# A change to a kernel

A Trainium2 kernel in raw Bass. Each change is traced through the code before it is run; then its result is given, and at the end why.

## The inputs

From the reference program:

~~~python
D_MODEL = 1024
BATCH = 1
SEQ = 2048
DEPTH = 1
HEAD_DIM = 64
NSA_HEADS = 8
NSA_KV_GROUPS = 2
NSA_GROUP_SIZE = NSA_HEADS // NSA_KV_GROUPS
CMP_BLOCK = 32
CMP_STRIDE = 16
CMP_HIDDEN = 128
SEL_BLOCK = 64
SEL_TOPK = 8
WINDOW = 512
NSA_Q_BLOCK = 64
FORCED_SCORE = 1e9
DIFF_HEADS = 4
DIFF_Q_BLOCK = 128
MOE_GROUPS = 4
EXPERTS_PER_GROUP = 4
N_EXPERTS = MOE_GROUPS * EXPERTS_PER_GROUP
MOE_TOPK = 2
EXPERT_FF = D_MODEL // 8
RMS_EPS = 1e-6
SUBLN_EPS = 1e-5
NEG_INF = -1e30
N_ALIBI_HEADS = NSA_HEADS + DIFF_HEADS
NSA_Q_COLS = NSA_HEADS * HEAD_DIM
NSA_KV_COLS = NSA_KV_GROUPS * HEAD_DIM
NSA_GATE_COLS = 3 * NSA_HEADS
DIFF_QK_COLS = DIFF_HEADS * 2 * HEAD_DIM
DIFF_V_COLS = DIFF_HEADS * 2 * HEAD_DIM
IN_COLS = NSA_Q_COLS + 6 * NSA_KV_COLS + NSA_GATE_COLS + 2 * DIFF_QK_COLS + DIFF_V_COLS + 2 * D_MODEL
kernel_name = 'hybrid_nsa_diffattn_hier_moe'
_drawn_inputs = setup_inputs
def setup_inputs(seed: int = 0) -> dict:
    key = jax.random.key(seed)
    ks = jax.random.split(key, 24)
    D, L, HD = D_MODEL, DEPTH, HEAD_DIM
    def nrm(k, shape, scale):
        return jax.random.normal(k, shape, jnp.float32) * scale
    def gain(k, shape):
        return 1.0 + 0.02 * jax.random.normal(k, shape, jnp.float32)
    return {
        'x': nrm(ks[0], (BATCH, SEQ, D), 1.0),
        'norm1_g': gain(ks[1], (L, D)),
        'w_in': nrm(ks[2], (L, D, IN_COLS), D ** -0.5),
        'cmp_pe': nrm(ks[3], (L, 2, CMP_BLOCK, HD), 0.02),
        'cmp_w1': nrm(ks[4], (L, 2, CMP_BLOCK * HD, CMP_HIDDEN), (CMP_BLOCK * HD) ** -0.5),
        'cmp_b1': nrm(ks[5], (L, 2, CMP_HIDDEN), 0.02),
        'cmp_w2': nrm(ks[6], (L, 2, CMP_HIDDEN, HD), CMP_HIDDEN ** -0.5),
        'cmp_b2': nrm(ks[7], (L, 2, HD), 0.02),
        'diff_lambda': nrm(ks[8], (L, 4, HD), 0.1),
        'diff_subln_g': gain(ks[9], (L, 2 * HD)),
        'w_branch_a': nrm(ks[10], (L, NSA_HEADS * HD, D), (NSA_HEADS * HD) ** -0.5),
        'w_branch_b': nrm(ks[11], (L, DIFF_HEADS * 2 * HD, D), (DIFF_HEADS * 2 * HD) ** -0.5),
        'w_out': nrm(ks[12], (L, D, D), D ** -0.5),
        'norm2_g': gain(ks[13], (L, D)),
        'router_grp_w': nrm(ks[14], (L, D, MOE_GROUPS), D ** -0.5),
        'router_grp_b': nrm(ks[15], (L, MOE_GROUPS), 0.01),
        'router_exp_w': nrm(ks[16], (L, D, MOE_GROUPS, EXPERTS_PER_GROUP), D ** -0.5),
        'router_exp_b': nrm(ks[17], (L, MOE_GROUPS, EXPERTS_PER_GROUP), 0.01),
        'exp_w_gate': nrm(ks[18], (L, N_EXPERTS, D, EXPERT_FF), D ** -0.5),
        'exp_w_up': nrm(ks[19], (L, N_EXPERTS, D, EXPERT_FF), D ** -0.5),
        'exp_w_down': nrm(ks[20], (L, N_EXPERTS, EXPERT_FF, D), EXPERT_FF ** -0.5),
        'final_norm_g': gain(ks[21], (D,)),
    }
def setup_inputs(seed=0):
    import zlib
    import numpy as np
    out = dict(_drawn_inputs(seed))
    spreads = {}
    factors = {'cmp_pe': 22.096,
     'cmp_b1': 8.0,
     'cmp_b2': 5.906,
     'diff_subln_g': 3.529,
     'router_grp_b': 64.0,
     'router_exp_b': 21.008,
     'final_norm_g': 7.514,
     'norm2_g': 3.836}
    for name, (base, spread) in spreads.items():
        noise = np.random.default_rng([zlib.crc32(name.encode()), seed]).standard_normal(out[name].shape)
        drawn = base * np.exp(spread * noise) if base else spread * noise
        out[name] = __import__('jax').numpy.asarray(drawn.astype(out[name].dtype))
    for name, factor in factors.items():
        out[name] = (out[name] * factor).astype(out[name].dtype)
    return out
~~~

## The kernel

This version passes the check below. Parts that the changes do not touch are left out, as marked.

~~~python
from contextlib import contextmanager
import numpy as np
from concourse.alu_op_type import AluOpType
D = 1024
T = 2048
P = 128
HD = 64
DT = D // P
NT = T // P
NCH = T // 512
NSA_HEADS, GROUPS, PAIRS = 8, 2, 4
DIFF_HEADS = 4
N_ALIBI = NSA_HEADS + DIFF_HEADS
CMP_BLOCK, CMP_STRIDE, CMP_HIDDEN = 32, 16, 128
NCMP = (T - CMP_BLOCK) // CMP_STRIDE + 1
SEL_BLOCK, SEL_TOPK, WINDOW = 64, 8, 512
NBLK = T // SEL_BLOCK
# ... lines 18 to 41 left out
def norm_and_v_projection(nc, d, ident, half, xnT, sums, w, w_in, spilled, v_stored):
# ... lines 43 to 49 left out
    with ExitStack() as ctx:
# ... lines 51 to 140 left out
        def _(dve):
# ... lines 142 to 162 left out
            def weights():
# ... lines 164 to 182 left out
            weights()
# ... lines 184 to 205 left out
        def _(act):
            for q in range(HALF):
# ... lines 208 to 212 left out
                nc.scalar.activation(out_of(q)[:, 0, 0:HC], pv[7 * q % RING][:, 0:HC], ACT.Copy).then_inc(kept_first, 1)
        @block.tensor
        def _(pe):
            def turn(m):
# ... lines 217 to 219 left out
                for dt in range(DT):
                    mm = nc.tensor.transpose(tr[dt // 4][:, dt % 4, :], xs[:, m % 2, dt * P:(dt + 1) * P], ident[:])
                mm.then_inc(tr_ready, 1)
            def product(q, i):
# ... lines 224 to 226 left out
                tokens, weights = ((b11, a11), (b21, a12), (t2, s2), (t1, s1), (t3, s3), (b22, s4), (t4, a22))[i]
# ... lines 228 to 246 left out
                for k in range(HK):
                    mm = nc.tensor.matmul(pv[n % RING][:, 0:HC], tokens[:, k, :], weights[:, k, :], start=(k == 0), stop=(k == HK - 1))
# ... lines 249 to 260 left out
    rows, at = slice(g * HD, (g + 1) * HD), slice(shifted * HD, (shifted + 1) * HD)
    return eng.dma_start(to[at, 0:T - 1], d["qkT"][T_KC + v][rows, shifted:T - 1 + shifted])
def t_projection(nc, d, s, xnT, sums, w, w_in, spilled, v_stored):
# ... lines 264 to 275 left out
    with ExitStack() as ctx:
        sem = ctx.enter_context(phase_semaphores(nc, [*w_in, *spilled, *v_stored]))
        sb = lambda name, shape: ctx.enter_context(nc.sbuf_tensor("p2_" + name, shape, fp32))
# ... lines 279 to 305 left out
        def weights(n):
# ... lines 307 to 336 left out
        def _(sp):
# ... lines 338 to 340 left out
            def store(u, half, cols):
                if u % UNITS == 0:
                    n = 2 * (4 * (u // UNITS) + sorted(FINAL.values()).index(FINAL[(half, cols)]) + 1)
# ... lines 344 to 389 left out
        def _(pool):
            for n in range(NN):
                u, i = where(n)
                y = weights(n)
# ... lines 394 to 416 left out
        def _(pe):
            def operands(n, k):
                y = weights(n)
# ... lines 420 to 473 left out
        def _(act):
            def snap(n, k):
# ... lines 476 to 478 left out
                nc.scalar.activation(kept[n % 2][k][:], bank[n % 2][0][:, 0:QT], ACT.Copy).then_inc((snap1, snap2, snap3)[k], 1)
            def copy_last(n):
                act.wait_ge(made[3], n + 1)
                wait_place(act, n)
                nc.scalar.activation(goes_to(n)[:, 1, 0:QT], bank[n % 2][0][:, 0:QT], ACT.Copy).then_inc(last_copied, 1)
            def scale_queries(u, half, cols):
                act.wait_ge(qscale_in, 16)
                act.wait_ge(folded, 7 * u + FINAL[(half, cols)])
                for t in range(2):
                    x = block_of(u, half, cols)[:, t]
                    nc.scalar.activation(x, x, ACT.Copy, scale=qscale[:, 2 * half + t:2 * half + t + 1]).then_inc(q_scaled, 1)
# ... lines 490 to 599 left out
def compress(nc, d, s, sem):
# ... lines 601 to 607 left out
    with ExitStack() as ctx:
# ... lines 609 to 614 left out
        spread = s.dist[:].rearrange("p (j h) -> p j h", h=CMP_HIDDEN)
# ... lines 616 to 664 left out
                pe.wait_ge(even_ready, 2 * v + g + 1)
                for j in range(NJ):
                    b = j // (NJ // 2)
                    mm = nc.tensor.matmul(ph[2 * v + g][:, 0:NCMP], w1[v][:, j, :], even[v][g][:, j % (NJ // 2), b:b + NCMP],
                                          start=(j == 0), stop=(j == NJ - 1))
                mm.then_inc(ph_ready, 1)
            def add_rows(v):
                pe.wait_ge(pe_w1_ready, v + 1)
                if v == 1:
                    pe.wait_ge(bias_ready, 1)
                nc.tensor.matmul(pb[:, v:v + 1], pe_w1[:, v, :], ones[:], start=True, stop=True).then_inc(pb_ready, 1)
            for v in range(2):
                compress_group(v, 0)
                add_rows(v)
                compress_group(v, 1)
            pe.wait_ge(small_in, 16 * 5)
            pe.wait_ge(hid_ready, 2)
            for g in range(GROUPS):
                nc.tensor.matmul(pk[:, 0:P], w2[:, g, :], hid[:, g, :], start=(g == 0), stop=(g == 1))
            pe.wait_ge(hid_ready, 4)
            for g in range(GROUPS):
                mm = nc.tensor.matmul(pv[:, g * HD:(g + 1) * HD], hid[:, 2 + g, :], w2v[:], start=True, stop=True)
            mm.then_inc(pkv_ready, 1)
        @block.vector
        def _(dve):
            nc.vector.memset(hid[:, :, NCMP:P], 0.0).then_inc(hid_zero, 1)
            nc.vector.memset(s.kc[:, NCMP:P], 0.0).then_inc(cleared, 1)
            nc.vector.memset(ones[:], 1.0)
            dve.wait_ge(pe_in, 16)
            for v in range(2):
                dve.wait_ge(w1_in[v], 16)
                if v == 1:
                    dve.wait_ge(pe_w1_ready, 1)
                nc.vector.tensor_tensor(spread, w1[v], pe_sb[:, v, :].unsqueeze(2).to_broadcast([P, NJ, CMP_HIDDEN]),
                                        ALU.mult).then_inc(spread_ready, 1)
                dve.wait_ge(spread_ready, v + 1)
                nc.vector.tensor_reduce(pe_w1[:, v, :], spread.rearrange("p j h -> p h j"), AX.X, ALU.add).then_inc(pe_w1_ready, 1)
                if v == 0:
                    dve.wait_ge(small_in, 16 * 5)
                dve.wait_ge(pb_ready, v + 1)
                nc.vector.tensor_tensor(bias[:, v:v + 1], pb[:, v:v + 1], b1[:, v:v + 1], ALU.add).then_inc(bias_ready, 1)
            dve.wait_ge(pkv_ready, 1)
            dve.wait_ge(cleared, 1)
            for g in range(GROUPS):
                rows = slice(g * HD, (g + 1) * HD)
                nc.vector.tensor_scalar(s.kc[rows, 0:NCMP], pk[rows, 0:NCMP], b2k[rows, :], None, ALU.add)
            nc.vector.tensor_tensor(s.vc[:, :, 0:HD], pv[:, 0:P].rearrange("p (g e) -> p g e", g=GROUPS),
                                    b2v[:].rearrange("p (g e) -> p g e", g=GROUPS), ALU.add)
        @block.scalar
        def _(act):
            for v, g in ((0, 1), (1, 0), (1, 1)):
                load_raw(nc.scalar, d, raw[v][g], v, g, 1).then_inc(raw_in[v][g], 16)
            for v in range(2):
                for g in range(GROUPS):
                    act.wait_ge(raw_in[v][g], 32)
                    nc.scalar.activation(even[v][g], raw[v][g].rearrange("p (b r) -> p r b", r=CMP_STRIDE)[:, 0:CMP_STRIDE:2, :],
                                         ACT.Copy).then_inc(even_ready, 1)
            act.wait_ge(hid_zero, 1)
            for v in range(2):
                act.wait_ge(bias_ready, v + 1)
                for g in range(GROUPS):
                    act.wait_ge(ph_ready, 2 * v + g + 1)
                    nc.scalar.activation(hid[:, 2 * v + g, 0:NCMP], ph[2 * v + g][:, 0:NCMP], ACT.Gelu_apprx_tanh,
                                         bias=bias[:, v:v + 1]).then_inc(hid_ready, 1)
def compressed_attention(nc, d, s, sem):
    from concourse import mybir
    from contextlib import ExitStack
    fp32 = mybir.dt.float32
    ALU = mybir.AluOpType
    ACT = mybir.ActivationFunctionType
    AX = mybir.AxisListType
    steps = [(c, i) for c in range(NCH) for i in range(PAIRS)]
    NS = len(steps)
    LAST = NS + 3
    slopes = [2.0 ** (-8.0 * (h + 1) / N_ALIBI) for h in range(NSA_HEADS)]
    sel_turn = {PAIRS * c + PAIRS + 1: c for c in range(NCH)}
    sel_choice = {PAIRS * c + PAIRS + 1 + g: (c, g) for c in range(NCH) for g in range(GROUPS)}
    ROWS = HD + NBLK
    with ExitStack() as ctx:
        sb = lambda name, shape: ctx.enter_context(nc.sbuf_tensor("a_" + name, shape, fp32))
# ... lines 745 to 751 stand in the diff
        top = sb("top", [P, GROUPS, 4, SEL_TOPK])
        stat = sb("stat", [P, 4, 5, GROUPS, 4])
        pq = [ctx.enter_context(nc.psum_tensor(f"a_pq{k}", [P, GROUPS, 4, P], fp32)) for k in range(2)]
        pt = [ctx.enter_context(nc.psum_tensor(f"a_pt{g}", [P, 4, P], fp32)) for g in range(GROUPS)]
        po = [ctx.enter_context(nc.psum_tensor(f"a_po{g}", [P, 512], fp32)) for g in range(GROUPS)]
        pi = po[0][:, 0:GROUPS * 4 * NBLK].rearrange("p (g j b) -> p g j b", g=GROUPS, b=NBLK)
        stored = [sem(f"a_stored{b}") for b in range(2)]
        scored, added, maxed, neg_ready, exp_done, chain, rate_ready, weight_ready, turned, copied, spread, factor_ready, valued, evicted, \
            summed, sum_turned, weighed, chosen, gates_ready = (sem("a_" + n) for n in (
                "scored", "added", "maxed", "neg_ready", "exp_done", "chain", "rate_ready", "weight_ready", "turned", "copied", "spread",
                "factor_ready", "valued", "evicted", "summed", "sum_turned", "weighed", "chosen", "gates_ready"))
        block = ctx.enter_context(nc.Block())
        def width(n):
            return 32 * (steps[n][0] + 1)
        @block.sync
        def _(sp):
            load_chunk(sp, d, s, 1)
            for g in range(GROUPS):
                sp.dma_start(s.vc[:, g, HD:HD + NBLK], d["overlap"]).then_inc(s.select_in, 16)
            sp.dma_start(s.keep_force[:], d["sel_keep_force"]).then_inc(s.select_in, 16)
            load_chunk(sp, d, s, 2)
            load_chunk(sp, d, s, 3)
            for n, (c, i) in enumerate(steps):
                sp.wait_ge(evicted, n + 1)
                for g in range(GROUPS):
                    sp.dma_start(d["ycT"][i][g * HD:(g + 1) * HD, c * 512:(c + 1) * 512], y[0:HD, n % 2, g, :]).then_inc(stored[n % 2], 16)
                if n == 3:
                    sp.dma_start(s.ks[:], d["qkT"][T_KS]).then_inc(s.kept_in, 16)
                    sp.dma_start(s.kw[:], d["qkT"][T_KW]).then_inc(s.kept_in, 16)
                if n in (4, 5):
                    load_queries(sp, d, s, n - 4)
                if n in (6, 8):
                    load_distances(sp, d, s, (n - 6) // 2)
                if n == 10:
                    sp.dma_start(s.b_wdist[:], d["win_dist"]).then_inc(s.b_const_in, 16)
            for b in range(2):
                sp.wait_ge(stored[b], 16 * NS)
        @block.gpsimd
        def _(pool):
            def make_weights(n):
                c, i = steps[n]
                rate = stat[:, n % 4, 3].rearrange("p g t -> p t g")
                by = s.gates[:, 4 * c:4 * c + 4, :].rearrange("p t (g i b) -> p b i t g", g=GROUPS, b=3)[:, 0, i]
                pool.wait_ge(rate_ready, n + 1)
                if n == 0:
                    pool.wait_ge(gates_ready, 1)
                if n >= 2:
                    pool.wait_ge(spread, n - 1)
                    pool.wait_ge(summed, n - 1)
                nc.gpsimd.tensor_tensor(weights[:, n % 2, :, :, 0:HD], by.unsqueeze(3).to_broadcast([P, 4, GROUPS, HD]),
                                        rate.unsqueeze(3).to_broadcast([P, 4, GROUPS, HD]), ALU.mult).then_inc(weight_ready, 1)
                nc.gpsimd.tensor_copy(weights[:, n % 2, :, :, HD:ROWS], rate.unsqueeze(3).to_broadcast([P, 4, GROUPS, NBLK])).then_inc(weight_ready, 1)
            def add_up(n):
                c, i = steps[n]
                acc, new = seen[HD:ROWS, c % 2], y[HD:ROWS, n % 2]
                pool.wait_ge(evicted, n + 1)
                pool.wait_ge(weight_ready, 2 * min(n + 2, NS))
                if n == NS - 1:
                    pool.wait_ge(s.b_first_masked, 4)
                if i == 0:
                    if c >= 2:
                        pool.wait_ge(sum_turned, c - 1)
                    nc.gpsimd.tensor_copy(acc, new).then_inc(summed, 1)
                else:
                    pool.wait_ge(summed, n)
                    nc.gpsimd.tensor_tensor(acc, acc, new, ALU.add).then_inc(summed, 1)
            make_weights(0)
# ... lines 819 to 825 stand in the diff
                    for j in range(2):
                        for g in range(GROUPS):
                            mask_row(s, nc.gpsimd.tensor_tensor, 0, j, g).then_inc(s.b_first_masked, 1)
                add_up(n)
        @block.tensor
        def _(pe):
            def scores(n):
                c, i = steps[n]
                w = width(n)
                if i == 0:
                    pe.wait_ge(s.q_in[c], 16)
                if n >= 2:
                    pe.wait_ge(added, n - 1)
                for j in range(4):
                    t = (4 * c + j) * P
                    for g in range(GROUPS):
                        rows = slice(g * HD, (g + 1) * HD)
                        mm = nc.tensor.matmul(pq[n % 2][:, g, j, 0:w], s.q[rows, i, t:t + P], s.kc[rows, 0:w], start=True, stop=True)
                mm.then_inc(scored, 1)
            def turn(n):
# ... lines 846 to 873 stand in the diff
            def turn_sum(c):
                pe.wait_ge(summed, PAIRS * (c + 1))
                pe.wait_ge(evicted, min(PAIRS * (c + 1) + 1, NS))
                for g in range(GROUPS):
                    for j in range(4):
                        mm = nc.tensor.transpose(pi[:, g, j, :], seen[HD:ROWS, c % 2, g, j * P:(j + 1) * P], s.ident[HD:ROWS, HD:ROWS])
                mm.then_inc(sum_turned, 1)
            scores(0)
            scores(1)
            for n in range(LAST):
                if n + 2 < NS:
                    scores(n + 2)
                if n < NS:
# ... lines 887 to 907 stand in the diff
                if n >= 2:
                    act.wait_ge(valued, n - 1)
                for g in range(GROUPS):
                    op = nc.scalar.activation(probT[0:w, n % 2, g, :], pt[g][0:w].rearrange("p a b -> p (a b)"), ACT.Copy)
# ... lines 912 to 927 stand in the diff
            def link(op):
                count[0] += 1
                op.then_inc(chain, 1)
                dve.wait_ge(chain, count[0])
            def maxima(n):
                c, i = steps[n]
                w = width(n)
                dve.wait_ge(scored, n + 1)
                if i == 0:
                    dve.wait_ge(s.cmp_dist_in[c], 16)
                if n >= 4:
                    dve.wait_ge(turned, n - 3)
                x = prob[n % 4][:, :, :, 0:w]
                away = s.cmp_dist[:, 4 * c:4 * c + 4, 0:w].unsqueeze(1).to_broadcast([P, GROUPS, 4, w])
                nc.vector.tensor_tensor(x, pq[n % 2][:, :, :, 0:w], away, ALU.add).then_inc(added, 1)
                dve.wait_ge(added, n + 1)
                nc.vector.tensor_reduce(stat[:, n % 4, 0], x, AX.X, ALU.max).then_inc(maxed, 1)
                dve.wait_ge(maxed, n + 1)
                nc.vector.scalar_tensor_tensor(out=stat[:, n % 4, 1], in0=stat[:, n % 4, 0], scalar=0.1 * NEG if c == 0 else 2 * NEG,
                                               in1=s.cmp_slope[:, i], op0=ALU.max, op1=ALU.mult).then_inc(neg_ready, 1)
            def rates(n):
                c, i = steps[n]
                total, rate = (stat[:, n % 4, k] for k in (2, 3))
                dve.wait_ge(exp_done, n + 1)
                if c == 0:
                    link(nc.vector.tensor_scalar(total, total, 0.5, None, ALU.max))
                    link(nc.vector.reciprocal(total, total))
                    nc.vector.tensor_tensor(rate, total, s.cmp_valid[:, 0:4].unsqueeze(1).to_broadcast([P, GROUPS, 4]), ALU.mult).then_inc(rate_ready, 1)
                else:
# ... lines 957 to 963 stand in the diff
                if n >= 2:
# ... lines 965 to 971 stand in the diff
                x = imp[:, g]
                if g == 0:
                    dve.wait_ge(sum_turned, c + 1)
                    if c == 0:
                        dve.wait_ge(s.select_in, 48)
                    if c >= 1:
                        dve.wait_ge(chosen, GROUPS * c)
                    whole = [P, GROUPS, 4, NBLK]
                    nc.vector.tensor_tensor(imp[:], pi, s.keep[:, ts, :].unsqueeze(1).to_broadcast(whole), ALU.mult).then_inc(weighed, 1)
                    dve.wait_ge(weighed, c + 1)
                link(nc.vector.tensor_tensor(x, x, s.force[:, ts, :], ALU.add))
                for j in range(4):
                    op = nc.vector.max(top[:, g, j, :], imp[:, g, j, :])
                link(op)
                for j in range(4):
                    op = nc.vector.match_replace(imp[:, g, j, :], top[:, g, j, :], imp[:, g, j, :], NEG)
                link(op)
                nc.vector.tensor_scalar(s.mask[:, g, ts, :], x, NEG, NEG, ALU.not_equal, ALU.mult).then_inc(chosen, 1)
# ... lines 990 to 1006 stand in the diff
def load_queries(sp, d, s, k):
    p = PAIR_ORDER[k]
    sp.dma_start(s.b_q[k % 2][:], d["qkT"][0:PAIRS, :, p * 2 * P:(p + 1) * 2 * P].rearrange("i p c -> p i c")).then_inc(s.b_q_in[k % 2], 16)
def load_distances(sp, d, s, k):
    for j in range(2):
        n = (2 * PAIR_ORDER[k] + j + 1) * P
        for g in range(GROUPS):
            sp.dma_start(s.b_sel[:, j, g, sel_at(k):sel_at(k) + n], d["dist"][:, T - n:T]).then_inc(s.b_dist_in[k % 2], 16)
def mask_row(s, add, k, j, g):
    t = 2 * PAIR_ORDER[k] + j
    n = 2 * (t + 1)
    x = s.b_sel[:, j, g, sel_at(k):sel_at(k) + (t + 1) * P].rearrange("p (b c) -> p b c", c=SEL_BLOCK)
    return add(x, x, s.mask[:, g, t, 0:n].unsqueeze(2).to_broadcast([P, n, SEL_BLOCK]), AluOpType.add)
def chunks_of(start, count):
    return [(k, min(512, start + count - k)) for k in range(start, start + count, 512)]
QUERY_ORDER = [3, 4, 8, 5, 12, 6, 15, 7, 14, 2, 13, 1, 11, 10, 0, 9]
def lagging(chunks_per_unit):
    due = []
    for n in chunks_per_unit:
        for _ in range(n):
            f = len(due)
            due.append(max(due[-1] if due else 0, f if n == 1 else f - 1, 0))
    return due
PAIR_ORDER = [4, 3, 5, 2, 6, 1, 7, 0]
def sparse_plan():
    units = [(p, i) for p in PAIR_ORDER for i in range(PAIRS)]
    flats, segs, first, last_sel, end = [], [], [], [], []
    for u, (p, i) in enumerate(units):
        first.append(len(flats))
        lo = [max(0, 2 * p + j - WINDOW // P) for j in range(2)]
        flats += [(u, "S", kb, (0, 1)) for kb in range(2 * p + 1)] + [(u, "S", 2 * p + 1, (1,))]
        last_sel.append(len(flats) - 1)
        flats += [(u, "W", kb, (0, 1)) for kb in range(lo[1], 2 * p + 1)]
        flats += [(u, "W", lo[0], (0,))] if lo[0] < lo[1] else []
        flats += [(u, "W", 2 * p + 1, (1,)), (u, "R", 0, (0, 1))]
        end.append(len(flats))
        for j in range(2):
            n = 2 * p + j + 1
            cuts = [0, n] if n <= 8 else [0, (n + 1) // 2, n]
            segs += [(u, "S", j, a, b - a, c) for c, (a, b) in enumerate(zip(cuts, cuts[1:]))]
        segs += [(u, "W", j, lo[j], 2 * p + j + 1 - lo[j], 0) for j in range(2)]
    NF, NS = len(flats), len(segs)
    cycles = (NF + 1) // 2
    wanted = {}
    for f, (u, b, _, _) in enumerate(flats):
        wanted.setdefault((u, b), f // 2)
    MARGIN, RATE = 5, 2.2
    at = [0] * NS
    room, c = RATE, 10 ** 9
    for n in reversed(range(NS)):
        u, b, _, _, k, _ = segs[n]
        latest = wanted[(u, b)] - MARGIN
        if latest < c:
            c, room = latest, RATE
        while room <= 0:
            c, room = c - 1, room + RATE
        room -= k / 2
        at[n] = c
    for n in range(NS):
        u, b = segs[n][0], segs[n][1]
        free = -2 if u < 2 else ((last_sel[u - 2] if b == "S" else end[u - 2] - 2) + 1) // 2
        at[n] = max(at[n], free, at[n - 1] if n else -2)
        assert at[n] + 2 <= wanted[(u, b)], (n, segs[n], at[n], wanted[(u, b)])
    return units, flats, segs, first, last_sel, end, cycles, at
def copiers(flats, segs, cycles, seg_cycle):
    CYCLE = 2000
    by_dve = [False] * len(flats)
    scaling, exping = {}, {}
    row = 0
    for n, (_, _, _, _, nb, _) in enumerate(segs):
        c = seg_cycle[n]
        scaling[c] = scaling.get(c, 0) + GROUPS * (nb * P * 1.2 + 150)
        row += nb
        if n + 1 == len(segs) or segs[n + 1][0:3] != segs[n][0:3]:
            exping[c + 1] = exping.get(c + 1, 0) + GROUPS * (row * P + 400)
            row = 0
    dve = act = 0
    for c in range(cycles):
        dve = max(dve - CYCLE, 0) + scaling.get(c, 0)
        act = max(act - CYCLE, 0) + exping.get(c, 0)
# ... lines 1087 to 1096 left out
def sparse_attention(nc, d, s):
# ... lines 1098 to 1104 left out
    NU, NF, NS = len(units), len(flats), len(segs)
# ... lines 1106 to 1115 left out
    segs_of = lambda u, b: [n for n in range(NS) if segs[n][0] == u and segs[n][1] == b]
    last_seg = {(u, b): segs_of(u, b)[-1] for u in range(NU) for b in "SW"}
    rows_done = [n for n in range(NS) if n + 1 == NS or segs[n + 1][0:3] != segs[n][0:3]]
# ... lines 1119 to 1121 left out
    for n in range(NS):
# ... lines 1123 to 1128 left out
    with ExitStack() as ctx:
        sb = lambda name, shape: ctx.enter_context(nc.sbuf_tensor("b_" + name, shape, fp32))
# ... lines 1131 to 1143 left out
        pt = [ctx.enter_context(nc.psum_tensor(f"b_pt{k}", [P, 512], fp32)) for k in range(2)]
        po = [ctx.enter_context(nc.psum_tensor(f"b_po{k}", [P, 512], fp32)) for k in range(2)]
        ya_in, stored = ([nc.alloc_semaphore(f"b_{n}{b}") for b in range(2)] for n in ("ya_in", "stored"))
        masked, scores_ready, scaled, max_ready, exp_done, inverted, rate_ready, turned, dve_copied, act_copied, \
            used, out_done, half_summed, y_ready = (nc.alloc_semaphore("b_" + n) for n in (
                "masked", "scores_ready", "scaled", "max_ready", "exp_done", "inverted", "rate_ready", "turned",
# ... lines 1150 to 1153 left out
        def copied(eng, f):
# ... lines 1155 to 1227 left out
        def _(pe):
# ... lines 1229 to 1246 left out
            def turn(f):
                u, kind, kb, tiles = flats[f]
                p, i = units[u]
                if f >= 2:
                    copied(pe, f - 2)
                if kind in "SW" and (f == first[u] or kind != flats[f - 1][1]):
                    pe.wait_ge(exp_done, exps_of_unit[u] - (4 if kind == "S" else 0))
                if kind == "R":
                    pe.wait_ge(rate_ready, 2 * u + 2)
                    for k in range(2):
                        for j in range(2):
                            mm = nc.tensor.transpose(pt[f % 2][:, (2 * k + j) * P:(2 * k + j + 1) * P],
                                                     rate[:, u % 2, k, j].rearrange("p g e -> p (g e)"), s.ident[:])
                else:
                    for g in range(GROUPS):
                        for j in tiles:
                            lo = 0 if kind == "S" else max(0, 2 * p + j - WINDOW // P)
                            at = g * len(tiles) * P + tiles.index(j) * P
                            mm = nc.tensor.transpose(pt[f % 2][:, at:at + P],
                                                     slot(u, kind, j)[:, g, (kb - lo) * P:(kb - lo + 1) * P], s.ident[:])
                mm.then_inc(turned, 1)
            def values(f):
                u, kind, kb, tiles = flats[f]
                copied(pe, f)
                if f == first[u] and u >= 2:
                    pe.wait_ge(out_done, u - 1)
                v0 = V_SEL if kind == "S" else V_WIN
                o = (0 if kind == "S" else 2 * P) + tiles[0] * P
                w = len(tiles) * P
                for g in range(GROUPS):
                    mm = nc.tensor.matmul(po[u % 2][g * HD:(g + 1) * HD, o:o + w], s.vsw[:, kb, v0 + g * HD:v0 + (g + 1) * HD],
                                          probT[:, f % 4, g * w:(g + 1) * w],
                                          start=(f == first[u] or (kind == "W" and flats[f - 1][1] == "S")),
                                          stop=(flats[f + 1][1] != kind))
                mm.then_inc(used, 1)
            for c in range(-2, cycles + 1):
# ... lines 1283 to 1287 left out
                for f in (2 * c - 2, 2 * c - 1):
                    if 0 <= f < NF and flats[f][1] in "SW":
                        values(f)
        @block.scalar
        def _(act):
            def exponential(n, g):
# ... lines 1294 to 1298 left out
                nc.scalar.activation(x, x, ACT.Exp, bias=neg[:, u % RING, k, j, g:g + 1],
                                     accum_out=total[:, u % RING, k, j, g:g + 1]).then_inc(exp_done, 1)
            def copy(f):
                u, kind, _, tiles = flats[f]
                act.wait_ge(turned, f + 1)
                if kind == "R":
                    if u >= 2:
                        act.wait_ge(out_done, u - 1)
                    nc.scalar.activation(scales[:, u % 2, :], pt[f % 2][:, :], ACT.Copy).then_inc(act_copied, 1)
                else:
# ... lines 1309 to 1312 left out
                    nc.scalar.activation(probT[:, f % 4, 0:w], pt[f % 2][:, 0:w], ACT.Copy).then_inc(act_copied, 1)
# ... lines 1314 to 1322 left out
        def _(dve):
# ... lines 1324 to 1352 left out
            def invert(u):
                dve.wait_ge(exp_done, exps_of_unit[u])
                z = total[:, u % RING].rearrange("p k j g -> p (k j g)")
                nc.vector.reciprocal(z, z).then_inc(inverted, 1)
            def copy(f):
# ... lines 1358 to 1363 left out
                nc.vector.tensor_copy(probT[:, f % 4, 0:w], pt[f % 2][:, 0:w]).then_inc(dve_copied, 1)
            def output(u):
                dve.wait_ge(used, unit_used[u])
                copied(dve, end[u] - 1)
                if u >= 2:
                    dve.wait_ge(y_ready, u - 1)
                nc.vector.tensor_tensor(part[:, u % 2, :], po[u % 2][:], scales[:, u % 2, :], ALU.mult).then_inc(out_done, 1)
# ... lines 1371 to 1387 left out
def differential_attention(nc, d, s):
# ... lines 1389 to 1405 left out
    NU, NS, NF = len(units), len(segs), len(flat)
    f_end = [segs[u[3]][3] if u[3] < NS else NF for u in units]
# ... lines 1408 to 1412 left out
    scored_at = [next(i for i in range(-LEAD, NS) if lead(i) >= j) for j in range(NS)]
# ... lines 1414 to 1425 left out
    with ExitStack() as ctx:
        sb = lambda name, shape: ctx.enter_context(nc.sbuf_tensor("d_" + name, shape, fp32))
# ... lines 1428 to 1440 left out
        pt = [ctx.enter_context(nc.psum_tensor(f"d_pt{k}", [P, 4, P], fp32)) for k in range(2)]
        po = [ctx.enter_context(nc.psum_tensor(f"d_po{k}", [P, 512], fp32)) for k in range(2)]
        in_sem = [[nc.alloc_semaphore(f"d_in{b}{c}") for c in range(NCH)] for b in range(2)]
        vals_in = [[nc.alloc_semaphore(f"d_vals_in{b}{c}") for c in range(NCH)] for b in range(2)]
        bias_ready, scores_ready, scaled, max_ready, exp_done, inverted, ratio_ready, combined, turned, \
            copied, used, out_done, squared, lam_step, lam_exp, rms_step = (nc.alloc_semaphore("d_" + n) for n in (
                "bias_ready", "scores_ready", "scaled", "max_ready", "exp_done", "inverted",
                "ratio_ready", "combined", "turned", "copied", "used", "out_done", "squared", "lam_step", "lam_exp", "rms_step"))
# ... lines 1449 to 1495 left out
        def _(pe):
# ... lines 1497 to 1513 left out
            def turn(f):
                u, k, w = flat[f]
                pe.wait_ge(combined, f + 1)
                if f >= 2:
                    pe.wait_ge(copied, f - 1)
                for j in range(w // P):
                    mm = nc.tensor.transpose(pt[f % 2][:, j, :], prob[0][u % 4][:, k + j * P:k + (j + 1) * P], s.ident[:])
                mm.then_inc(turned, 1)
            def values(f):
                u, k, w = flat[f]
                pe.wait_ge(copied, f + 1)
                if f == f_first[u] and u >= 2:
                    pe.wait_ge(out_done, u - 1)
                    pe.wait_ge(squared, u - 1)
                h, t, _, _ = units[u]
                for c in range(NCH):
                    if opens.get((h, c)) == u and f == f_first[u]:
                        pe.wait_ge(vals_in[h % 2][c], 16 * (h // 2 + 1))
                for j in range(w // P):
                    mm = nc.tensor.matmul(po[u % 2][:, 0:P], probT[:, f % 4, j, :], vals[units[u][0] % 2][:, k // P + j, :],
                                          start=(k == 0 and j == 0), stop=(f + 1 == f_end[u] and j == w // P - 1))
                mm.then_inc(used, 1)
            for i in range(-LEAD, NS):
                for j in range(lead(i - 1) + 1 if i > -LEAD else 0, lead(i) + 1):
                    scores(j)
                if i >= 0:
                    for f in range(segs[i][3], segs[i][3] + len(segs[i][2])):
                        turn(f)
                        if f >= LAG:
                            values(f - LAG)
            for f in range(NF - LAG, NF):
                values(f)
        @block.scalar
        def _(act):
            act.wait_ge(lam_step, 2)
            nc.scalar.activation(lam[:, 2:4], lam[:, 0:2], ACT.Exp).then_inc(lam_exp, 1)
            def exponential(u, m):
# ... lines 1551 to 1553 left out
                nc.scalar.activation(x, x, ACT.Exp, bias=stat[:, u % RING, m:m + 1],
                                     accum_out=stat[:, u % RING, 2 + m:3 + m]).then_inc(exp_done, 1)
            def copy(f):
# ... lines 1557 to 1560 left out
                nc.scalar.activation(probT[:, f % 4, 0:w, :], pt[f % 2][:, 0:w, :], ACT.Copy).then_inc(copied, 1)
            def sum_squares(u):
# ... lines 1563 to 1566 left out
                nc.scalar.activation(square[:], po[u % 2][:, 0:P], ACT.Square, scale=stat[:, u % RING, 4:5],
                                     accum_out=s.ssq[:, t, h:h + 1]).then_inc(squared, 1)
            for i in range(-LEAD, NS):
# ... lines 1570 to 1579 left out
            for u in range(NU):
                if output_at[u] == NS - 1:
                    sum_squares(u)
        @block.vector
        def _(dve):
# ... lines 1585 to 1614 left out
            def combine(u):
                dve.wait_ge(exp_done, 2 * u + 2)
# ... lines 1617 to 1625 left out
            def output(u):
                h, t, _, _ = units[u]
                dve.wait_ge(used, f_end[u])
                nc.vector.tensor_scalar(s.yb[:, t, h * P:(h + 1) * P], po[u % 2][:, 0:P], stat[:, u % RING, 4:5], None, ALU.mult).then_inc(out_done, 1)
            for i in range(-LEAD, NS):
# ... lines 1631 to 1638 left out
def transpose_branches(nc, d, s):
# ... lines 1640 to 1646 left out
    with ExitStack() as ctx:
# ... lines 1648 to 1691 left out
        def _(act):
            for n, (k, c) in enumerate(steps):
                if n % 2 == 0:
                    act.wait_ge(b_turned, n + 1)
                    nc.scalar.activation(s.ybT[:, k, c * 512:(c + 1) * 512], pb[n % BANKS][:].rearrange("p a b -> p (a b)"), ACT.Copy,
                                         scale=s.subln[:, 0:1]).then_inc(b_copied[0], 1)
        @block.tensor
        def _(pe):
            for n, (k, c) in enumerate(steps):
# ... lines 1701 to 1704 left out
                for j in range(4):
                    mm = nc.tensor.transpose(pb[n % BANKS][:, j, :], s.yb[:, 4 * c + j, k * P:(k + 1) * P], s.ident[:])
                mm.then_inc(b_turned, 1)
GATE_RING = 4
MERGE_STEPS = [(c, m) for c in range(NCH) for m in range(DT)]
# ... lines 1710 to 1717 left out
def merge_branches(nc, d, s):
# ... lines 1719 to 1723 left out
    NS, OUT_RING, SUMS_FROM = len(MERGE_STEPS), 4, 2 * DT
    with ExitStack() as ctx:
# ... lines 1726 to 1734 left out
        def _(sp):
            for n, (c, m) in enumerate(MERGE_STEPS):
                sp.wait_ge(gated, n + 1)
                if n + GATE_RING < NS:
# ... lines 1739 to 1748 left out
            for b in range(OUT_RING):
                sp.wait_ge(stored[b], 16 * NS // OUT_RING)
# ... lines 1751 to 1765 left out
        def _(act):
            for n in range(NS):
# ... lines 1768 to 1771 left out
        def _(dve):
# ... lines 1773 to 1782 left out
            for n in range(NS):
# ... lines 1784 to 1793 left out
        def _(pool):
# ... lines 1795 to 1799 left out
            for n in range(NS):
# ... lines 1801 to 1805 left out
def project_and_route(nc, d, s):
# ... lines 1807 to 1815 left out
    with ExitStack() as ctx:
        sem = ctx.enter_context(phase_semaphores(nc))
        sb = lambda name, shape: ctx.enter_context(nc.sbuf_tensor("o_" + name, shape, fp32))
# ... lines 1819 to 1827 left out
        pt = [ctx.enter_context(nc.psum_tensor(f"o_pt{k}", [P, 4, P], fp32)) for k in range(2)]
# ... lines 1829 to 1899 left out
        def _(pe):
            def product(k, i):
# ... lines 1902 to 1905 left out
                tokens, weights = ((a11, b11), (s2, t2), (a12, b21), (s3, t3), (s1, t1), (s4, b22), (a22, t4))[i]
# ... lines 1907 to 1919 left out
                for m in range(HK):
                    mm = nc.tensor.matmul(ps[n % RING][:], tokens[:, m, :], weights[:, m, :], start=(m == 0), stop=(m == HK - 1))
                mm.then_inc(made, 1)
            def turn(n):
# ... lines 1924 to 1926 left out
                for dt in range(DT):
                    mm = nc.tensor.transpose(pt[dt // 4][:, dt % 4, :], xg[:, n % 2, dt * P:(dt + 1) * P], s.ident[:])
# ... lines 1929 to 1953 left out
        def _(act):
# ... lines 1955 to 1959 left out
            def scale(k, b):
# ... lines 1961 to 1964 left out
                nc.scalar.activation(xg[:, b, :], h[:, b, :], ACT.Copy, scale=stat[:, b, 2:3]).then_inc(scaled, 1)
            def keep(k):
# ... lines 1967 to 1969 left out
                nc.scalar.activation(kept[:, k % 2, 0, :], ps[7 * k % RING][:], ACT.Copy).then_inc(kept_first, 1)
            def copy(n):
# ... lines 1972 to 1974 left out
                for k in range(2):
                    cp = nc.scalar.activation(xgT[:, 4 * k:4 * k + 4, :], pt[k][:], ACT.Copy)
# ... lines 1977 to 2035 left out
ROUTE_CONST = ("before", "tokens", "steps_of", "lane", "tile_doubles", "tile_numbers")
# ... lines 2037 to 2056 left out
        def sb(name, shape):
            return ctx.enter_context(nc.sbuf_tensor("r_" + name, shape, fp32))
        ones = sb("ones", [P, P])
        constants = [sb(n, [P, k]) for n, k in zip(ROUTE_CONST, (P, NT, NT, P, MAXT + 1, MAXT + 1))]
        before, tokens, steps_of, lane, doubles, numbers = constants
# ... lines 2062 to 2067 left out
        both = sb("both", [P, NT, NG, NE])
# ... lines 2069 to 2236 left out
def experts(nc, d, s):
# ... lines 2238 to 2244 left out
    with ExitStack() as ctx:
        def sb(name, shape, dt=fp32):
            return ctx.enter_context(nc.sbuf_tensor("e_" + name, shape, dt))
# ... lines 2248 to 2255 left out
        py = [ctx.enter_context(nc.psum_tensor(f"e_py{k}", [P, 512], fp32)) for k in range(2)]
# ... lines 2257 to 2292 left out
        def _(pe):
            ends = register_ends(pe)
            def turn_x(i, b):
                pe.wait_ge(gathered[b], 16 * i + 16)
                for dt in range(DT):
                    mm = nc.tensor.transpose(px[dt // 4][:, dt % 4, :], x[b][:, dt * P:(dt + 1) * P], s.ident[:])
# ... lines 2299 to 2308 left out
            for g in range(NG):
                pe.wait_ge(s.gu_in[g], 16)
                pe.wait_ge(s.d_in[g], 16)
                with pe.Fori(ends[g], ends[g + 1]) as i:
                    for b in range(2):
# ... lines 2314 to 2322 left out
                        nc.tensor.transpose(ph[:], hid[:], s.ident[:]).then_inc(hid_turned, 1)
# ... lines 2324 to 2327 left out
        def _(act):
            ends = register_ends(act)
            def copy_x(n):
                act.wait_ge(x_turned, n + 1)
                nc.scalar.activation(xT[:, 4:8, :], px[1][:], ACT.Copy).then_inc(xT_ready, 1)
            def store(i, b):
                act.wait_ge(y_ready, 2 * i + b + 1)
                act.wait_ge(y_stored[b], 16 * i + 16)
                nc.scalar.activation(y[b][:, 0:512], py[0][:], ACT.Copy).then_inc(y_copied, 1)
# ... lines 2337 to 2451 left out
def program(nc, d, out):
# ... lines 2453 to 2466 left out
    with ExitStack() as ctx:
        def sb(scope, name, shape, dt=fp32):
            return scope.enter_context(nc.sbuf_tensor(name, shape, dt))
        s = OnChip()
        s.ident = sb(ctx, "ident", [P, P])
        s.half = sb(ctx, "half", [P, 1])
        const_in = nc.alloc_semaphore("const_in")
        with nc.Block() as block:
            @block.sync
            def _(sp):
                sp.dma_start(s.ident[:], d["ident"]).then_inc(const_in, 16)
# ... lines 2478 to 2482 left out
        with ExitStack() as early:
# ... lines 2484 to 2494 left out
            norm_and_v_projection(nc, d, s.ident, s.half, xnT, sums, w, w_in, spilled, v_stored)
# ... lines 2496 to 2498 left out
        with ExitStack() as attention:
# ... lines 2500 to 2507 left out
            with ExitStack() as nsa:
# ... lines 2509 to 2520 left out
                s.b_first_masked = nc.alloc_semaphore("b_first_masked")
                with ExitStack() as cmp:
# ... lines 2523 to 2534 left out
                    s.select_in = nc.alloc_semaphore("select_in")
# ... lines 2536 to 2581 left out
def lay_out(inputs):
# ... lines 2583 to 2631 left out
    r["ident"] = np.eye(P, dtype=np.float32)
# ... lines 2633 to 2664 left out
~~~

## The check

Each version is built for the chip and then run in the instruction-level simulator with its race detector on. The run must end, and the outputs must be finite and agree with the reference within bounds. A version can fail by a data race, a semaphore race, a deadlock, NaN or inf, wrong values, a read of memory that it has not written, or a refusal by the build. The simulator fills memory that was never written with NaN and refuses most reads of bytes that still belong to an earlier tile. The race detector takes semaphore waits and drains, with what follows from them, as order. Queue order serves between TensorE's matmuls and transposes, except in the row-tile case below; on another engine it does not order a compute instruction's write after an earlier compute instruction's read, whatever the distance. It also counts as data races, when nothing orders them, two engines on one PSUM bank and 32-partition quadrant, reads included; two matmuls from different row tiles of one tiling mode into one bank and quadrant; and two Pool instructions in which different Q7 cores both read or both write the same 16 partitions, the cores being counted from each operand's start partition. A wait on an engine's compute instruction covers its earlier compute instructions. Most reads of SBUF or PSUM bytes last written under another tensor's name are refused, padding included.

## Change 1, to the kernel above

~~~diff
--- before.py
+++ after.py
@@ -745,7 +745,7 @@
         prob = [sb(f"prob{k}", [P, GROUPS, 4, P]) for k in range(4)]
         probT = sb("probT", [P, 2, GROUPS, 512])
         weights = sb("weights", [P, 2, 4, GROUPS, ROWS])
-        factor = sb("factor", [P, GROUPS, 512])
+        factor = sb("factor", [P, 2, GROUPS, 512])
         y = sb("y", [P, 2, GROUPS, 512])
         seen = sb("seen", [P, 2, GROUPS, 512])
         imp = sb("imp", [P, GROUPS, 4, NBLK])
@@ -806,7 +806,7 @@
                 acc, new = seen[HD:ROWS, c % 2], y[HD:ROWS, n % 2]
                 pool.wait_ge(evicted, n + 1)
                 pool.wait_ge(weight_ready, 2 * min(n + 2, NS))
-                if n == NS - 1:
+                if n >= NS - 2:
                     pool.wait_ge(s.b_first_masked, 4)
                 if i == 0:
                     if c >= 2:
@@ -819,7 +819,7 @@
             for n in range(NS):
                 if n + 1 < NS:
                     make_weights(n + 1)
-                if n == NS - 1:
+                if n == NS - 2:
                     pool.wait_ge(s.b_dist_in[0], 64)
                     pool.wait_ge(summed, n)
                     pool.wait_ge(chosen, GROUPS * (2 * PAIR_ORDER[0] // 4 + 1))
@@ -846,28 +846,28 @@
                 w = width(n)
                 pe.wait_ge(exp_done, n + 1)
                 if n >= 1:
-                    pe.wait_ge(copied, n)
+                    pe.wait_ge(factor_ready, GROUPS * n)
                 for g in range(GROUPS):
                     for j in range(4):
                         mm = nc.tensor.transpose(pt[g][0:w, j, :], prob[n % 4][:, g, j, 0:w], s.ident[:])
                 mm.then_inc(turned, 1)
             def spread_weights(n):
                 pe.wait_ge(weight_ready, 2 * n + 2)
-                if n >= 1:
+                pe.wait_ge(copied, n + 1)
+                for g in range(GROUPS):
+                    for j in range(4):
+                        mm = nc.tensor.transpose(pt[g][0:ROWS, j, :], weights[:, n % 2, j, g, :], s.ident[:])
+                mm.then_inc(spread, 1)
+            def values(n):
+                w = width(n)
+                pe.wait_ge(copied, n + 1)
+                if n == 0:
+                    pe.wait_ge(s.select_in, 48)
+                else:
                     pe.wait_ge(evicted, n)
                 ready = [c for at, c in sel_turn.items() if at <= n]
                 if ready:
                     pe.wait_ge(weighed, ready[-1] + 1)
-                for g in range(GROUPS):
-                    for j in range(4):
-                        mm = nc.tensor.transpose(po[g][0:ROWS, j * P:(j + 1) * P], weights[:, n % 2, j, g, :], s.ident[:])
-                mm.then_inc(spread, 1)
-            def values(n):
-                w = width(n)
-                pe.wait_ge(copied, n + 1)
-                pe.wait_ge(factor_ready, GROUPS * (n + 1))
-                if n == 0:
-                    pe.wait_ge(s.select_in, 48)
                 for g in range(GROUPS):
                     mm = nc.tensor.matmul(po[g][0:ROWS, :], s.vc[0:w, g, :], probT[0:w, n % 2, g, :], start=True, stop=True)
                 mm.then_inc(valued, 1)
@@ -887,21 +887,22 @@
                     turn(n)
                 if 1 <= n <= NS:
                     values(n - 1)
+                if n < NS:
+                    spread_weights(n)
                 if n in sel_turn:
                     turn_sum(sel_turn[n])
-                if n < NS:
-                    spread_weights(n)
         @block.scalar
         def _(act):
-            def exponentials(n):
+            def exponentials(n, groups):
                 c, i = steps[n]
                 act.wait_ge(neg_ready, n + 1)
-                for g in range(GROUPS):
+                for g in groups:
                     for j in range(4):
                         x = prob[n % 4][:, g, j, 0:width(n)]
                         op = nc.scalar.activation(x, x, ACT.Exp, bias=stat[:, n % 4, 1, g, j:j + 1], scale=slopes[PAIRS * g + i],
                                                   accum_out=stat[:, n % 4, 2, g, j:j + 1])
-                op.then_inc(exp_done, 1)
+                if g == GROUPS - 1:
+                    op.then_inc(exp_done, 1)
             def copy(n):
                 w = width(n)
                 act.wait_ge(turned, n + 1)
@@ -912,16 +913,20 @@
                 op.then_inc(copied, 1)
             def keep_factor(n):
                 act.wait_ge(spread, n + 1)
-                nc.scalar.activation(factor[0:ROWS, 0, :], po[0][0:ROWS, :], ACT.Copy).then_inc(factor_ready, 1)
+                if n >= 2:
+                    act.wait_ge(evicted, n - 1)
+                nc.scalar.activation(factor[0:ROWS, n % 2, 0, :], pt[0][0:ROWS].rearrange("p a b -> p (a b)"), ACT.Copy).then_inc(factor_ready, 1)
             act.wait_ge(s.vsw_in, 16)
             nc.scalar.activation(s.gates[:], s.vsw[:, :, V_GATE:V_DIFF], ACT.Sigmoid).then_inc(gates_ready, 1)
-            exponentials(0)
-            exponentials(1)
+            exponentials(0, range(GROUPS))
+            exponentials(1, range(GROUPS))
             for n in range(NS):
                 copy(n)
                 if n + 2 < NS:
-                    exponentials(n + 2)
+                    exponentials(n + 2, [0])
                 keep_factor(n)
+                if n + 2 < NS:
+                    exponentials(n + 2, [1])
         @block.vector
         def _(dve):
             count = [0]
@@ -957,7 +962,7 @@
                     nc.vector.reciprocal(rate, total).then_inc(rate_ready, 1)
             def keep_factor(n):
                 dve.wait_ge(spread, n + 1)
-                nc.vector.tensor_copy(factor[0:ROWS, 1, :], po[1][0:ROWS, :]).then_inc(factor_ready, 1)
+                nc.vector.tensor_copy(factor[0:ROWS, n % 2, 1, :], pt[1][0:ROWS].rearrange("p a b -> p (a b)")).then_inc(factor_ready, 1)
             def evict(n):
                 dve.wait_ge(valued, n + 1)
                 dve.wait_ge(factor_ready, GROUPS * (n + 1))
@@ -965,7 +970,7 @@
                     dve.wait_ge(stored[n % 2], 32 * (n // 2))
                     dve.wait_ge(summed, n - 1)
                 for g in range(GROUPS):
-                    op = nc.vector.tensor_tensor(y[0:ROWS, n % 2, g, :], po[g][0:ROWS, :], factor[0:ROWS, g, :], ALU.mult)
+                    op = nc.vector.tensor_tensor(y[0:ROWS, n % 2, g, :], po[g][0:ROWS, :], factor[0:ROWS, n % 2, g, :], ALU.mult)
                 op.then_inc(evicted, 1)
             def choose(c, g):
                 ts = slice(4 * c, 4 * c + 4)
@@ -990,17 +995,18 @@
             dve.wait_ge(s.cmp_const_in, 32)
             maxima(0)
             maxima(1)
+            rates(0)
             for n in range(LAST):
-                if n < NS:
-                    rates(n)
+                if n + 1 < NS:
+                    rates(n + 1)
                 if n + 2 < NS:
                     maxima(n + 2)
                 if 1 <= n <= NS:
                     evict(n - 1)
+                if n < NS:
+                    keep_factor(n)
                 if n in sel_choice:
                     choose(*sel_choice[n])
-                if n < NS:
-                    keep_factor(n)
 SELW = 20 * P
 def sel_at(k):
     return 0 if k % 2 == 0 else SELW - (2 * PAIR_ORDER[k] + 2) * P
~~~

### Trace

1. Hunks, in order.
 - `factor` goes from [P, GROUPS, 512] to [P, 2, GROUPS, 512], 4096 to 8192 bytes per partition.
 - `add_up` takes its `s.b_first_masked` wait at n >= 14 instead of 15 (NS = 16).
 - The Pool mask block moves from n == 15 to n == 14.
 - PE: `turn` waits on `factor_ready` instead of `copied`. `spread_weights` writes `pt[g]` instead of `po[g]` and waits on `copied`. `values` takes over the `evicted` and `weighed` waits and drops `factor_ready`.
 - PE loop: `spread_weights(n)` comes before `turn_sum`.
 - ACT: `exponentials` is split by group, and `exp_done` rises only at g == 1. `keep_factor` reads `pt[0]`, writes slot n % 2 and waits on `evicted`.
 - DVE: `keep_factor` reads `pt[1]`; `evict` reads slot n % 2; `rates` runs one step earlier; `keep_factor` precedes `choose`.

2. Space and shape. `a_` growth is 4 KiB. The visible `a_` tensors come to about 57 KiB, but the sizes of the `s.` tensors are left out, so no total can be formed; nothing printed puts it near the limit. PSUM is unchanged: pq 2 x 2 banks, pt 2, po 2, making 8. `pt[0][0:ROWS].rearrange("p a b -> p (a b)")` is [96, 512], as is the factor slice. ROWS = 96 output partitions fit `pt[g]`, and each transpose writes 128 columns inside one bank.

3. Does anything touch a `pt` bank while PE writes it? For step n, `turn(n)` writes it, then ACT `copy(n)` reads both banks and raises `copied` to n+1. `spread_weights(n)` has `pe.wait_ge(copied, n + 1)` before it overwrites. ACT then reads `pt[0]` and DVE `pt[1]`, both after `spread` n+1. `turn(n+1)` waits for `factor_ready` >= 2(n+1). For n = 0: copied 1, spread 1, factor_ready 2, then turn(1). At n = 15 nothing follows. ACT and DVE read different banks. At w = 128 the spread leaves partitions 96 to 127 alone, but the next `copy` reads only what a fresh `turn` wrote. All `pt` writes take K = 128 inputs, so no row tiles differ. Closed.

4. `factor_ready` has two incrementing engines. Can wait 2n be met by ACT's n+1 and DVE's n-1? ACT `keep_factor(n)` needs `spread` n+1, whose instruction follows `turn(n)` on PE, and that waited for 2n. ACT's extra increment therefore cannot exist until both engines have made n. For `evict(n-1)` waiting on 2n, the value may already be 2n+1, but only after 2n was reached by the intended increments. Closed by `pe.wait_ge(factor_ready, GROUPS * n)`.

5. Factor slot reuse. `keep_factor(n)` overwrites what `evict(n-2)` read. ACT has `act.wait_ge(evicted, n - 1)`. DVE has no such line, and DVE queue order does not order a write after a read. Is there a chain? In PE iteration n, `values(n-1)` runs first and waits `evicted` >= n-1, which is `evict(n-2)`. `spread_weights(n)` follows, and DVE waits `spread` >= n+1. At n = 2: values(1) waits evicted 1, spread becomes 3, DVE writes slot 0. At n = 15: values(14) waits evicted 14. Ordered. The read after write in `evict` is covered by its own `factor_ready` wait.

6. `po` banks. `values(n)` waits `evicted` >= n, so the previous eviction has read both banks. `turn_sum(0)` at PE n = 5 comes after values(4) and waits evicted 5, so values(4) has completed and been read; it also waits summed 4. This matters because `turn_sum` writes `pi`, which lies in `po[0]`, the bank that `evict(4)` reads. The next writer, values(5) at PE n = 6, has ready = [0] and waits weighed 1, raised when DVE has read `pi`. c = 1 and 2 repeat at 9 and 13. c = 3 at n = 17 waits evicted 16 and no `values` follows. At n = 0 the `select_in` wait of 48 still precedes the read of `s.vc`. Closed.

7. Exponentials. `exponentials(n + 2, [0])` leaves g = 0, so no increment; the [1] call ends at g = 1 and increments once. After both prologue calls `exp_done` is 2; ACT iteration n makes it n+3. The wait on the last op covers group 0's ops. Readers `turn(n+2)` and `rates(n+2)` wait n+3. Correct.

8. Earlier `rates`. `rates(n+1)` writes `stat[(n+1)%4, 3]`, last read by Pool `make_weights(n-3)`. DVE has already waited for `spread` >= n in `keep_factor(n-1)`, which implies `weight_ready` for n-1 and everything before. The accumulator slot is rewritten by ACT only after `neg_ready` for that step, issued by DVE after the old `rates`. `maxima` keeps its `turned` wait. `chain` still has one engine only. The `else` head of `rates` is left out except for its reciprocal line, and it is unchanged.

9. Deadlock, middle trip n = 5. DVE rates(6) needs exp_done 7, from ACT iteration 4 after spread 5. maxima(7) needs scored 8; PE scores(7) needs added 6. PE turn(5) needs exp_done 6 and factor_ready 10, from iteration 4. values(4) needs copied 5, evicted 4. evict(4) then runs. spread_weights(5) needs weight_ready 12: Pool make_weights(5) ran in Pool iteration 4, needing rate_ready 6 (DVE iteration 4), spread 4 and summed 4. copied 6 needs valued 4. `keep_factor(5)` runs on both engines, then choose(0, 0) needs sum_turned 1, issued after the spread. No cycle. First trip: rates(0) needs exp_done 1, given by neg_ready 1 and `vsw_in`; spread(0) needs weight_ready 2 and `gates_ready`, issued before the exponentials.

10. Pool at n = 14. make_weights(15) needs rate_ready 16, spread 14, summed 14; rates(15) is in DVE iteration 14 and needs exp_done 16 from ACT iteration 13. The mask block needs b_dist_in[0] = 64 (four DMAs issued at sync n = 6), summed 14 and chosen 2 * (8 // 4 + 1) = 6. chosen 6 is choose(2, 1) at DVE n = 14, after evict(13) and keep_factor(14). keep_factor(14) needs spread 15, hence weight_ready 30, made in Pool iteration 13. Nothing there needs add_up(14). Meanwhile evict(14) wants summed 13 and evict(15) wants summed 14, both present. choose(3, 0) needs summed 16, after the masks. No cycle.

11. Q7 core conflicts. `add_up` starts at partition 64, so its cores differ from those of full-width instructions on partitions 64 to 95. Masks come after `summed` >= 14, that is add_up(13). add_up(14) waits `s.b_first_masked` 4 through the changed `if n >= NS - 2`, and weight_ready 32. add_up(15) repeats a satisfied wait. `make_weights(m)` waits summed m-1 for m >= 2, covering the add_up just before it. Ordered.

12. Remaining reuse: `probT` slot n % 2 is rewritten after valued n-1, and `weights` slot n % 2 after spread n-1. `y` keeps its stored and summed waits. `imp` in the moved `choose` keeps its `chosen` wait. VectorE and ScalarE may read PSUM and write SBUF fp32, so the new operands are legal by the Trainium skill's PSUM page.

13. Weighing: no fault found. The riskiest new access is DVE's write of `factor[0:ROWS, n % 2, 1, :]`, which has no wait of its own on the earlier eviction. It is closed through `pe.wait_ge(evicted, n)` in `values`, ahead of the spread. The other delicate one is the shared use of `pt`, closed by `pe.wait_ge(factor_ready, GROUPS * n)`. Residual doubt lies in the SBUF total. The forecast is a pass.

Verdict before the run: it passes the check (chance of passing: 90 in 100).

### Result

The version passed the check.

## Why change 1 passed

A near version failed with a data race:

~~~text
RaceCondition: Serialization hazard (Pool instruction with Q7 core 4 reading SBUF partitions 64-79 then Pool instruction with Q7 core 0 reading SBUF partitions 64-79): the earlier instruction is Pool instruction #549 and engine Pool is only synchronized with Pool instructions through #545 when the current instruction issues; two Q7 cores both reading, or both writing, the same 16 SBUF partitions at the same time can corrupt data and hang the Pool engine (seen on trn2 hardware). Make the Pool engine wait for the earlier instruction's completion before it issues the current one.
Earlier instruction:
[cut]
~~~

From that version to this one:

~~~diff
--- before.py
+++ after.py
@@ -807,5 +807,5 @@
                 pool.wait_ge(evicted, n + 1)
                 pool.wait_ge(weight_ready, 2 * min(n + 2, NS))
-                if n == NS - 1:
+                if n >= NS - 2:
                     pool.wait_ge(s.b_first_masked, 4)
                 if i == 0:
~~~

Moving the mask block from `if n == NS - 1:` to `if n == NS - 2:` puts four `mask_row` instructions directly before `add_up(14)` on Pool. The masks start at partition 0, so core 4 serves partitions 64 to 79. `add_up` works on `seen[HD:ROWS, ...]` and `y[HD:ROWS, ...]`, which start at partition 64, so there core 0 serves those same partitions.

The other waits of `add_up(14)` are `evicted` 15, `weight_ready` 32 and `summed` 14. None of them covers the masks. What does is `if n >= NS - 2:` with `pool.wait_ge(s.b_first_masked, 4)`: two j times two g give exactly four increments.

The near version kept `if n == NS - 1:`, so only `add_up(15)` waited. Its message names core 4, then core 0, both reading partitions 64-79, with #549 earlier and Pool synchronized only through #545. The gap of four matches the four masks, so #549 is likely the last mask and the later instruction likely `add_up(14)`; the later one is not named.

The rule comes from the message and the check: two Q7 cores must not both read, or both write, the same 16 partitions unordered. The Trainium skill's GPSIMD page adds that consecutive Pool instructions are no barrier between cores. Before the change, the masks preceded `add_up(15)`, and the old condition covered that.

The trace in hindsight. The forecast was right. Step 11 decided it: it saw that `add_up` starts at partition 64 and so uses other cores, and closed the pair by `b_first_masked` 4 through `if n >= NS - 2:`. Step 13 ranked two other accesses as riskier, but step 11 had closed the real one.

Step 2 is false in "about 57 KiB": the visible `a_` tensors sum to 57,216 bytes, which is 55.9 KiB.

The pass settles the SBUF doubt of step 13, since the build found space. It also bears out the shared use of `pt` and the second `factor` slot in the simulator; no chip run is shown. Step 8 is false in saying that the head of the `else` branch of `rates` is left out: the kernel prints the branch, and the `nc.vector.reciprocal(rate, total)` line is the whole of it. Its conclusion that the branch is unchanged holds.

To carry over. When a block of full-width Pool instructions moves in front of a Pool instruction whose operands start at partition 64, check that a wait that covers the block, or an explicit drain, on Pool stands before the instruction now following; where the order rests on a wait guarded by a condition on the loop index, that condition must move with the block.
